# A change to a kernel

A Trainium2 kernel in raw Bass. Each change is traced through the code before it is run; then its result is given, and at the end why.

## The inputs

From the reference program:

~~~python
D_MODEL = 1024
BATCH = 1
SEQ = 512
DEPTH = 2
DEC_BATCH = 8
DEC_SEQ = 4
PAST_LEN = 2048
PAGE_SIZE = 128
H_A = 4
DK_A = 64
DV_A = 128
GATE_RANK = 16
GATE_TAU = 16.0
CHUNK = 64
H_B = 8
P_B = 64
N_B = 64
G_B = 2
CONV_W = 4
D_B = H_B * P_B
CONV_DIM = D_B + 2 * G_B * N_B
POOL_WINDOWS = (2, 4, 8, 16)
POOL_GROUP = 128
D_C = len(POOL_WINDOWS) * POOL_GROUP
POOL_BUF = max(POOL_WINDOWS) - 1
H_D = 8
HD_D = 64
D_D = H_D * HD_D
MOBA_BLOCK = 256
MOBA_TOPK = 3
MOBA_QBLOCK = 32
ROT_DIM = HD_D // 4
ROPE_THETA = 500000.0
N_GROUPS = 4
EXP_PER_GROUP = 8
TOP_FINE = 2
D_EXPERT = 256
D_AB_OUT = H_A * DV_A + D_B
D_CD_OUT = D_C + D_D
DN_ALPHA = (2 * DEPTH) ** 0.25
DN_BETA = (8 * DEPTH) ** -0.25
LN_EPS = 1e-5
RMS_EPS = 1e-6
kernel_name = 'hybrid_gla_ssd_pool_moba_hmoe_step'
~~~

The reference program's inputs, by name, type and shape:

~~~text
x_prompt: float32 [1, 512, 1024]
x_sample: float32 [8, 4, 1024]
state_gla: float32 [8, 4, 64, 128]
state_ssm: float32 [8, 8, 64, 64]
state_conv: float32 [8, 3, 768]
state_pool: float32 [8, 15, 512]
cache_k: float32 [160, 128, 8, 64]
cache_v: float32 [160, 128, 8, 64]
page_table: int32 [8, 16]
ab_w_in: float32 [1024, 2840]
ab_w_gate2: float32 [16, 256]
ab_b_gate: float32 [256]
ab_gla_norm: float32 [128]
ab_conv_w: float32 [4, 768]
ab_conv_b: float32 [768]
ab_dt_bias: float32 [8]
ab_a_log: float32 [8]
ab_d_skip: float32 [8]
ab_ssm_norm: float32 [512]
ab_w_out: float32 [1024, 1024]
cd_w_in: float32 [1024, 2048]
cd_w_pool: float32 [4, 128, 128]
cd_pool_scale: float32 [512]
cd_w_out: float32 [1024, 1024]
moe_w_coarse: float32 [2, 1024, 4]
moe_b_coarse: float32 [2, 4]
moe_w_fine: float32 [2, 4, 1024, 8]
moe_b_fine: float32 [2, 4, 8]
moe_w_gate_up: float32 [2, 4, 8, 1024, 512]
moe_w_down: float32 [2, 4, 8, 256, 1024]
ln_g: float32 [2, 2, 1024]
ln_b: float32 [2, 2, 1024]
~~~

## The kernel

This version passes the check below. Parts that the changes do not touch are left out, as marked.

~~~python
from contextlib import ExitStack
import numpy as np
import concourse.bass as bass
from concourse import mybir
F32 = mybir.dt.float32
I32 = mybir.dt.int32
ALU = mybir.AluOpType
ACT = mybir.ActivationFunctionType
AX = mybir.AxisListType
D = 1024
KD = D // 128
SEQ, NB, NS = 512, 8, 4
NTOK = SEQ + NB * NS
TILES = [(t, 128) for t in range(4)] + [(4, NB * NS)]
ORDER = TILES[4:] + TILES[:4]
# ... lines 16 to 21 left out
NE, SLOT, DE = 32, 64, 256
NPAIR = (NE + (2 * NTOK - NE) // SLOT + 1) // 2
NTILE = 2 * NPAIR
ROWS = 640
# ... lines 26 to 76 left out
class Count:
    def __init__(self, eng, sem):
        self.eng, self.sem, self.n = eng, sem, 0
# ... lines 80 to 87 left out
class Scope(ExitStack):
    used, kept = [], {}
    def __init__(self, nc, name):
        super().__init__()
        self.nc, self.name = nc, name
    def sb(self, name, shape, dt=F32):
        return self.enter_context(self.nc.sbuf_tensor(f"{self.name}_{name}", shape, dt))
    def ps(self, name, cols=512):
        return self.enter_context(self.nc.psum_tensor(f"{self.name}_psum_{name}", [128, cols], F32))
    def sem(self, name):
        if f"{self.name}_{name}" in self.kept:
            return self.kept[f"{self.name}_{name}"]
        sem = self.enter_context(self.nc.semaphore(f"{self.name}_{name}"))
        self.used.append(sem.num)
        return sem
    def block(self):
        return self.enter_context(self.nc.Block())
def tok0(t):
    return 128 * t
def reset_stage(nc):
    nums, Scope.used = sorted(set(Scope.used)), []
    with Scope(nc, "reset") as s:
# ... lines 110 to 120 left out
def sum_in_quarters(nc, out, N, lhsT, rhs):
    w = N // 4
    for k in range(KD):
        for q in range(4):
# ... lines 125 to 136 stand in the diff
            "paired", "gb_in", "added", "dve_steps", "var_in", "root", "mean_in", "normed", "final", "T_in", "T_out"))
        y_in = [s.sem(f"y_in{i}") for i in range(5)]
        stored = s.sem("stored") if out else s.sem("rows_stored")
        block = s.block()
        @block.sync
        def _(sp):
            for t, P in ORDER:
                for k in range(2):
                    row = ROWS * k + tok0(t)
# ... lines 146 to 151 stand in the diff
                    dst = out[0][0, tok0(t):tok0(t) + P, :] if t < 4 else out[1].rearrange("b s d -> (b s) d")
                else:
                    dst = rows[tok0(t):tok0(t) + P, :]
                sp.dma_start(dst, X[:P, t, :]).then_inc(stored, 16)
            sp.wait_ge(stored, 16 * 5)
        @block.gpsimd
        def _(pool):
            for t, P in ORDER:
                pool.wait_ge(y_in[t], 32)
                nc.gpsimd.tensor_tensor(y[t][:P, 0, :], y[t][:P, 0, :], y[t][:P, 1, :], ALU.add).then_inc(paired, 1)
        if xT is not None:
            @block.tensor
            def _(pe):
                for i, (t, P) in enumerate(ORDER):
# ... lines 166 to 168 left out
                    for c in range(KD):
# ... lines 170 to 173 left out
        def _(dve):
# ... lines 175 to 197 left out
            for i in range(6):
                if i < 5:
                    add(i, *ORDER[i])
                if i >= 1:
                    affine(i - 1, *ORDER[i - 1])
                if i < 5:
                    scale(i, *ORDER[i])
        @block.scalar
        def _(act):
            for i in range(6):
                if i < 5:
                    t, P = ORDER[i]
# ... lines 210 to 214 left out
                if xT is not None and i >= 1:
                    t, P = ORDER[i - 1]
                    act.wait_ge(T_in, i)
                    for h in range(2):
                        last = nc.scalar.activation(xT[:, 4 * h:4 * h + 4, tok0(t):tok0(t) + P],
                                                    pt[h][:, :4 * P].rearrange("p (c n) -> p c n", c=4), ACT.Copy)
                    last.then_inc(T_out, 1)
class MixerInputs:
    def __init__(self, A, s):
        self.convst = s.sb("convst", [128, 6, NB * 3])
        self.cw = s.sb("cw", [128, 6, 5])
        self.wgd = s.sb("wgd", [128, KD, 32])
        self.wg2 = s.sb("wg2", [128, 264])
        self.bg = s.sb("bg", [128, 264])
        self.heads = s.sb("heads", [128, 16])
        self.norms = s.sb("norms", [128, 640])
        self.small = [(self.cw[:, :, :], A["conv_taps_T"]),
                      (self.convst[:, :, :], A["conv_state_T"]),
                      (self.wg2[:, :], A["w_gate2_dt"]),
                      (self.bg[:, 0:256], A["ab_b_gate"].partition_broadcast(128)),
                      (self.bg[:, 256:264], A["ab_dt_bias"].partition_broadcast(128)),
                      (self.heads[:, 0:8], A["ab_a_log"].partition_broadcast(128)),
# ... lines 237 to 246 stand in the diff
        xbcP, xbcS = s.sb("xbcP", [128, 6, 3 + SEQ]), s.sb("xbcS", [128, 6, NB, 3 + NS])
# ... lines 248 to 250 left out
        vS, zS, rS = (s.sb(x, [32, 512]) for x in ("vS", "zS", "rS"))
# ... lines 252 to 263 left out
        spare = X[:, :, :].rearrange("p t n -> p (t n)")
# ... lines 265 to 271 stand in the diff
        yo, skip = [yo0, early[:, 0:1024]], [skip, early[:, 1024:1536]]
        z2, r2 = [z20, early[:, 1536:2048]], [r20, early[:, 2048:2560]]
        Qm = logit[:, :, :].rearrange("p t n -> p (t n)")[:, 0:1024].rearrange("p (x b n) -> p x b n", x=4, b=NB)
        Cm = gT[:, 0:512].rearrange("p (g b n) -> p g b n", g=2, b=NB)
        BT = xbcC[:, 4, :]
        ps = [s.ps(f"{i}") for i in range(8)]
        pa, pb, px, pr0, pr1, pc = ps[0:6]
        (summed, by_act, by_dve, dv, ac, gd_in, small_in, const_in, table_in, state_in, norm_in, heads_exp, convolved,
         ends_in, log_in, soft_in, silu_x) = (s.sem(x) for x in (
             "summed", "by_act", "by_dve", "dve_steps", "act_steps", "gates_in", "small_in", "consts_in", "table_in",
             "states_in", "norms_in", "heads_exp", "convolved", "ends_ready", "log_ready", "soft_ready", "silu_x"))
        (based, rowed, crossed, sums_out, exps, later_in, decayed, carried, wexp, weighed, att, masked, upd, states, outs, y_out, o_out,
         o_sq, gated, y_sq, root, final, zmask, old_used, added, new_g, new_s) = (s.sem(x) for x in (
             "based", "rowed", "crossed", "sums_out", "exps", "later_in", "decayed", "carried", "wexp", "weighed", "att", "masked",
             "updated", "states", "outs", "y_out", "o_out", "o_squared", "gated", "y_squared", "root", "final",
             "zmask", "old_used", "added", "new_g", "new_s"))
# ... lines 288 to 293 stand in the diff
        FIRST += [f"{x}{f}{h}" for f in range(2) for x in "qk" for h in range(2)]
        THEN = ["vSp", "zSp", "v0", "vS", "rSp", "zS", "rS", "z0", "r0", "v1", "z1", "r1", "f40", "f41", "v2", "z2",
                "f00", "f01", "r2", "v3", "f10", "f11", "z3", "r3", "f20", "f21", "f30", "f31"]
        NAMES = FIRST + THEN
        ACTS = {n for n in FIRST if n[0] in "xqk" and n[2] == "0"}
        ACTS |= {"zS", "rS"} | {f"{x}{t}" for x in "zr" for t in range(4)} | {f"f{t}0" for t in range(5)}
        NO = {n: i for i, n in enumerate(NAMES)}
        def bank(n):
            i = NO[n]
            return ps[i % 8] if i < len(FIRST) else ps[6 + (i - len(FIRST)) % 2]
        def copied(eng, n):
            acts = n in ACTS
            eng.wait_ge(by_act if acts else by_dve, sum((m in ACTS) == acts for m in NAMES[:NO[n] + 1]))
        def ready(eng, n):
            eng.wait_ge(summed, NO[n] + 1)
# ... lines 309 to 313 left out
        def _(sp):
            pieces = A["ab_w_in"].rearrange("(k p) n -> p k n", p=128)
            def piece(i, a, b):
                sp.dma_start(w[i][:, :, 0:b - a], pieces[:, :, a:b]).then_inc(w_in[i], 16)
            sp.dma_start(I.wgd[:, :, :], A["w_gate_dt"]).then_inc(gd_in, 16)
            for h in range(2):
                sp.dma_start(xT[:, 4 * h:4 * h + 4, :], A["x_T"][:, 4 * h:4 * h + 4, :]).then_inc(tok_in[h], 16)
# ... lines 321 to 324 left out
            sp.dma_start(consts[:, :], A["consts"]).then_inc(const_in, 16)
            piece(2, 0, 512)
            ready(sp, "x21")
# ... lines 328 to 330 left out
            ready(sp, "x51")
# ... lines 332 to 334 left out
            sp.dma_start(row[:, :], A["page_table"].rearrange("b n -> (b n)").unsqueeze(0)).then_inc(late, 16)
            for dst, src in I.late:
                sp.dma_start(dst, src).then_inc(norm_in, 16)
            ready(sp, "k11")
            piece(2, 1024, 1536)
            sp.wait_ge(ends_in, 1)
            sp.dma_start(A["conv_T"], ends[:, :, :]).then_inc(stored, 16)
            sp.wait_ge(new_g, 1)
# ... lines 343 to 348 stand in the diff
            sp.wait_ge(late, 16)
            sp.wait_ge(stored, 16 * 5)
        @block.tensor
        def _(pe):
            mm = nc.tensor.matmul
            def begin(n):
                i = NO[n]
                if i < len(FIRST):
                    if i >= 8:
                        copied(pe, NAMES[i - 8])
                elif i < len(FIRST) + 2:
                    b = 6 + i - len(FIRST)
                    copied(pe, NAMES[max(m for m in range(len(FIRST)) if m % 8 == b)])
                else:
                    copied(pe, NAMES[i - 2])
                return bank(n)
            def gates(h):
                out = begin(f"g{h}")
                for k in range(KD):
# ... lines 368 to 370 left out
                    last = mm(out[32 * q:32 * q + 32, 0:HALF], I.wgd[:, k, :], xT[:, k, HALF * h:HALF * h + HALF],
                              start=(k < 4), stop=(k >= 4), tile_position=(0, 32 * q), skip_group_check=True)
                last.then_inc(summed, 1)
            def feature(n, i, c0):
                for h in range(2):
                    out = begin(f"{n}{h}")
                    for k in range(KD):
                        last = mm(out[:, 0:HALF], w[i][:, k, c0:c0 + 128], xT[:, k, HALF * h:HALF * h + HALF],
                                  start=(k == 0), stop=(k == KD - 1))
                    last.then_inc(summed, 1)
            def logits():
                copied(pe, "g1")
                pe.wait_ge(small_in, 16 * 7)
                for t, P in TILES:
                    out = begin(f"L{t}")
                    mm(out[:P, 0:264], gT[:, tok0(t):tok0(t) + P], I.wg2[:, :], start=True, stop=True).then_inc(summed, 1)
            def rows_of(x, t, i):
                out = begin(f"{x}{t}")
                for k in range(KD):
                    last = mm(out[:, :], xT[:, k, tok0(t):tok0(t) + 128], w[i][:, k, :], start=(k == 0), stop=(k == KD - 1))
# ... lines 391 to 398 left out
            def sample_sum(x, i):
                out = begin(f"{x}S")
                copied(pe, f"{x}Sp")
                mm(out[0:32, :], C("sum4"), part[i][:, :], start=True, stop=True).then_inc(summed, 1)
            def base(i):
# ... lines 404 to 414 left out
                else:
                    pe.wait_ge(states, 2 * (i - 1))
# ... lines 417 to 435 left out
            def rows(i):
# ... lines 437 to 470 left out
            def outputs(i):
                t, P, tk = tile(i)
                vv = v2[t % 2] if t < 4 else vS
                pe.wait_ge(masked, i + 1)
# ... lines 475 to 496 left out
                pe.wait_ge(states, 2 * t + 1)
# ... lines 498 to 541 left out
            pe.wait_ge(w_in[0], 16)
# ... lines 543 to 546 left out
            pe.wait_ge(w_in[1], 16)
            for f in range(3):
                feature(f"x{3 + f}", 1, 128 * f)
            pe.wait_ge(w_in[2], 16)
# ... lines 551 to 553 left out
            pe.wait_ge(w_in[0], 32)
            sample_parts("v", 0)
            pe.wait_ge(w_in[1], 32)
# ... lines 557 to 559 left out
            rows(0)
            sample_sum("v", 0)
            pe.wait_ge(w_in[2], 32)
# ... lines 563 to 573 left out
            for i in range(1, 5):
                base(i)
                rows(i)
# ... lines 577 to 589 left out
                    rows_of("v", 3, 0)
                elif i == 4:
# ... lines 592 to 597 stand in the diff
            go, c = nc.scalar.activation, Count(act, ac)
            def half_of(n, dst, scale=1.0):
                ready(act, n)
# ... lines 601 to 609 left out
            def logs():
                copied(act, "L4")
# ... lines 612 to 614 left out
            def silu_rows(n, dst, after=None):
                ready(act, n)
# ... lines 617 to 620 left out
            def decays(i):
                t, P, tk = tile(i)
                act.wait_ge(based, i + 1)
                b = pa[:, 0:256].rearrange("p (f n) -> p f n", f=2)[:, :, :P]
                go(ecum[i % 2][:P, :], pb[:P, 0:16], ACT.Exp)
                n = 16 if t < 4 else 64
                go(el[:, 0:n], pb[:, 16:16 + n], ACT.Exp).then_inc(sums_out, 1)
                go(eb[:, :, :P], b, ACT.Exp)
                go(enb[:, :, :P], b, ACT.Exp, scale=-1.0)
                go(esuf[:P, :], pa[:P, 256:512], ACT.Exp).then_inc(exps, 1)
                act.wait_ge(rowed, i + 1)
                for half in range(2):
                    last = go(W[:P, 4 * half:4 * half + 4, :P],
                              (pr0, pr1)[half][:P, 0:4 * P].rearrange("p (h n) -> p h n", h=4), ACT.Exp)
                last.then_inc(wexp, 1)
            def square_o(i):
# ... lines 637 to 641 left out
                for h in range(4):
                    src = yo[i % 2][:P, h * 128:(h + 1) * 128] if t == 4 else px[:P, h * 128:(h + 1) * 128]
# ... lines 644 to 652 left out
            def turned(i):
                t, P, tk = tile(i)
                ready(act, f"f{t}0")
                go(xT[:, 0:4, tk], bank(f"f{t}0")[:, :4 * P].rearrange("p (c n) -> p c n", c=4), ACT.Copy).then_inc(by_act, 1)
# ... lines 657 to 699 left out
        def _(dve):
# ... lines 701 to 772 left out
            def mask(i):
                t, P, tk = tile(i)
                dve.wait_ge(att, i + 1)
                V.tensor_tensor(At[:P, :, :P], pr1[:P, :].rearrange("p (h n) -> p h n", h=4)[:, :, :P],
                                C("tri_p" if t < 4 else "tri_s")[:P, :P].unsqueeze(1).to_broadcast([P, 4, P]),
                                ALU.mult).then_inc(masked, 1)
            def advance(i):
                t = SEQNO[i]
                for cc in range(2):
# ... lines 782 to 793 left out
                    last.then_inc(states, 1)
                    dve.wait_ge(states, ch + 1)
            def leave(i):
# ... lines 797 to 808 left out
                V.tensor_tensor(y, y, pc[:P, :], ALU.add).then_inc(y_out, 1)
                if t < 4:
                    copied(dve, f"r{t}")
                    dve.wait_ge(o_sq, i + 1)
                    V.tensor_tensor(o, px[:P, :], r2[t % 2][:P, :], ALU.mult).then_inc(o_out, 1)
# ... lines 814 to 843 left out
            def turned(i):
                t, P, tk = tile(i)
                ready(dve, f"f{t}1")
                V.tensor_copy(xT[:, 4:8, tk], bank(f"f{t}1")[:, :4 * P].rearrange("p (c n) -> p c n", c=4)).then_inc(by_dve, 1)
# ... lines 848 to 936 left out
            for n, pu in enumerate((pa, pb, px, pc)):
# ... lines 938 to 941 left out
            for n, pu in enumerate((pr0, pr1, px, pc)):
# ... lines 943 to 947 left out
            for i in range(1, 5):
# ... lines 949 to 956 left out
                if i == 3:
                    copy("v3", v2[1])
# ... lines 959 to 965 left out
def rank(V, c, dst, val, gt, eq, lt):
# ... lines 967 to 973 left out
    c.step(V.tensor_tensor(gt, gt, eq, ALU.add))
# ... lines 975 to 988 stand in the diff
        self.down_in = [M.sem(f"down_in{i}") for i in range(self.RING)]
        self.w_gu = A["moe_w_gate_up"].rearrange("l g e (p j) f -> (l g e p) (j f)", p=128)
        self.w_dn = A["moe_w_down"].rearrange("l g e (p j) d -> (l g e p) (j d)", p=128)
        self.l = l
    def load_up(self, eng, i, halves=(0, 1)):
        for h in halves:
            part = slice(2048 * h, 2048 * h + 2048)
            for a in range(2):
                row = (self.l * NE + 2 * i + a) * 128
                eng.dma_start(self.wg[2 * (i % self.RING) + a][:, part], self.w_gu[row:row + 128, part])\
                   .then_inc(self.up_in[h][i % self.RING], 16)
    def load_down(self, eng, i):
        for a in range(2):
            row = (self.l * NE + 2 * i + a) * 128
            eng.dma_start(self.wd[2 * (i % self.RING) + a][:, :], self.w_dn[row:row + 128, :])\
               .then_inc(self.down_in[i % self.RING], 16)
    def load(self, eng, i, half_used, multiplied, projected):
        eng.wait_ge(half_used, i - self.RING + 1)
        self.load_up(eng, i, (0,))
        eng.wait_ge(multiplied, i - self.RING + 1)
        self.load_up(eng, i, (1,))
        eng.wait_ge(projected, i - self.RING + 1)
        self.load_down(eng, i)
    def fill(self, eng, pairs):
        for i in pairs:
            self.load_up(eng, i)
            self.load_down(eng, i)
    def rows(self, pool, xd, i, landed):
# ... lines 1017 to 1023 stand in the diff
        st, mv = s.sb("st", [128, 5, 2, 6]), s.sb("mv", [128, 5, 2])
        rstd, nmr = s.sb("rstd", [128, 5]), s.sb("nmr", [128, 5])
        wr, br = s.sb("wr", [128, KD, 36]), s.sb("br", [128, 36])
        gbT, wrg, wrb = s.sb("gbT", [128, 2, KD]), s.sb("wrg", [128, KD, 36]), s.sb("wrb", [128, 72])
# ... lines 1028 to 1041 left out
        to = s.sb("to", [128, 2, NPAIR])
        gate = s.sb("gate", [128, 2, 5])
        free = xT[:, :, :].rearrange("p k n -> p (k n)")
        ohr = free[:, 0:1280].rearrange("p (a n) -> p a n", a=10)
        ci = free[:, 1280:1280 + 30 * NPAIR].rearrange("p (a b n) -> p a b n", a=10, b=3)
        at = 1280 + 30 * NPAIR
        far = free[:, at:at + 320].rearrange("p (a n) -> p a n", a=10)
# ... lines 1049 to 1056 stand in the diff
             "gb_in", "router_in", "summed", "added", "dve_steps", "var_in", "root", "mean_in", "normed", "final",
             "T_in", "T_out", "logits", "logits_copied", "assigned", "ranked", "counted", "positioned", "placed", "tiled",
             "exp_in", "exp_out", "onehots", "destined", "shared", "toks", "told", "blank", "rows_stored", "router_scaled",
             "router_prepared", "prepared_copied"))
        w_in = [s.sem(f"w_in{h}") for h in range(2)]
        x_in = [s.sem(f"x_in{i}") for i in range(5)]
# ... lines 1063 to 1077 stand in the diff
            for i, (t, P) in enumerate(ORDER):
                if i == 4:
                    sp.wait_ge(summed, 10)
                    E.load_up(sp, E.RING - 1)
                sp.wait_ge(final, i + 1)
                sp.dma_start(rows[tok0(t):tok0(t) + P, :], X[:P, t, :]).then_inc(stored, 16)
            E.load_down(sp, E.RING - 1)
            sp.wait_ge(stored, 16 * 5)
        @block.gpsimd
        def _(pool):
            for x in E.xg:
# ... lines 1089 to 1091 left out
            pool.wait_ge(stored, 16 * 5)
            for i in range(2):
                E.rows(pool, rows, i, s.kept[f"e{l}_rows{i}"])
        @block.tensor
# ... lines 1096 to 1104 stand in the diff
                    last = sum_in_quarters(nc, pp[h], 512, lambda k: mixT[:, k, 512:544], lambda k: w[h][:, k, :])
                else:
                    for k in ks:
                        last = nc.tensor.matmul(pp[(2 * i + h) % 3][:P, :], mixT[:, k, tok0(t):tok0(t) + P],
                                                w[h][:, k, :], start=(k == 0), stop=(k == KD - 1))
                if ks[-1] == KD - 1:
                    last.then_inc(summed, 1)
            def prepare():
                pe.wait_ge(scaled, 1)
                last = nc.tensor.matmul(pm[0][:, 0:72], C("ones"), wrb[:, :], start=True, stop=True)
                last.then_inc(prepared, 1)
            def flip(i, h):
                t, P = ORDER[i]
# ... lines 1118 to 1124 left out
            def score(i, h):
                t, P = ORDER[i]
# ... lines 1127 to 1131 left out
                for k in range(4 * h, 4 * h + 4):
                    last = nc.tensor.matmul(pm[i % 2][:P, 0:36], xT[:, k, tok0(t):tok0(t) + P],
                                            wrg[:, k, :], start=(k == 0), stop=(k == KD - 1))
# ... lines 1135 to 1141 left out
                last = nc.tensor.matmul(pr[:, 32 * i:32 * i + 32], C("before"), mine,
                                        start=(i == 0), stop=(i == 4), skip_group_check=True)
# ... lines 1144 to 1151 left out
                    last = nc.tensor.matmul(pm[1][0:32, 0:8], A12[:, i, :], C("ones")[:, 0:8], start=(i == 0), stop=(i == 4))
                last.then_inc(counted, 1)
# ... lines 1154 to 1168 stand in the diff
                    project(i, 1, second)
            flip(4, 0)
            project(4, 1, second[:2])
            score(4, 0)
            project(4, 1, second[2:])
# ... lines 1174 to 1177 left out
            idle_products(nc, C, pp[1], 7)
# ... lines 1179 to 1181 left out
            nc.tensor.matmul(pm[0][:, 0:32], tilesT[:, 0:1].to_broadcast([32, 128]), C("before")[0:32, 0:32],
                             start=True, stop=True)
            nc.tensor.matmul(pm[0][:, 32:64], tilesT[:, 0:1].to_broadcast([32, 128]), C("tri_p")[0:32, 0:32],
                             start=True, stop=True).then_inc(placed, 1)
            idle_products(nc, C, pp[1], 8)
# ... lines 1187 to 1192 left out
            idle_products(nc, C, pp[1], 3)
# ... lines 1194 to 1198 left out
        def _(dve):
            c, V = Count(dve, dv), nc.vector
            lt8 = C("lt8").rearrange("p (n m) -> p n m", n=8)
            def add(i, h):
                t, P = ORDER[i]
                if h == 0:
                    dve.wait_ge(x_in[t], 16)
                dve.wait_ge(summed, 2 * i + h + 1)
                x = X[:P, t, 512 * h:512 * h + 512]
                sums = [(pp[(2 * i + h) % 3][:P, :], x)]
                if t == 4:
                    sums = [(pp[h][32 * q:32 * q + 32, 0:128], x[:, 128 * q:128 * q + 128]) for q in range(4)]
                for f, part in sums:
                    last = V.scalar_tensor_tensor(out=part, in0=part, scalar=ALPHA, in1=f, op0=ALU.mult, op1=ALU.add)
# ... lines 1213 to 1350 left out
            V.tensor_tensor(E.tokof[:, :], to[:, 0, :], to[:, 1, :], ALU.add).then_inc(told, 1)
# ... lines 1352 to 1387 left out
def expert_stage(nc, name, C, E, xT, xd, yd):
# ... lines 1389 to 1391 left out
    with Scope(nc, name) as s:
        wg, wd = E.wg, E.wd
# ... lines 1394 to 1397 left out
        px = [s.ps(f"x{i}") for i in range(2)]
        pg = [s.ps(f"g{i}") for i in range(2)]
        ph = s.ps("h")
        py = [s.ps(f"y{i}") for i in range(2)]
        wx = [s.sem(f"extra_weights{i}") for i in range(NR)]
        xl = [s.sem(f"rows{i}") for i in range(2)]
        ys = [s.sem(f"kept{i}") for i in range(2)]
# ... lines 1405 to 1410 left out
        def _(pool):
            def rows(i):
# ... lines 1413 to 1463 left out
        def _(pe):
# ... lines 1465 to 1473 left out
            def gate_up(i, h):
                if i < main:
                    pe.wait_ge(E.up_in[h][i % NR], 32 * (i // NR + 1))
# ... lines 1477 to 1497 left out
            def down(i):
                if i < main:
                    pe.wait_ge(E.down_in[i % NR], 32 * (i // NR + 1))
# ... lines 1501 to 1545 left out
        def _(act):
            def run(lo, hi):
                copy_x(lo, 0, act, xta)
                for i in range(lo, hi + 1):
# ... lines 1550 to 1559 left out
                    if i < hi:
# ... lines 1561 to 1563 left out
                        nc.scalar.activation(sg, pg[i % 2][:, 0:DE], ACT.Silu).then_inc(sl, 1)
# ... lines 1565 to 1570 left out
        def _(dve):
            def run(lo, hi):
                copy_x(lo, 1, dve, xtd)
                for i in range(lo, hi + 1):
# ... lines 1575 to 1578 left out
                    if i < hi:
# ... lines 1580 to 1582 left out
                        nc.vector.tensor_tensor(hh, sg, pg[i % 2][:, DE:2 * DE], ALU.mult).then_inc(hr, 1)
# ... lines 1584 to 1588 left out
class PageLoads:
    def __init__(self, nc, A, slots, table, kpages, pages, k_in, g_in, v_in):
        self.nc, self.slots, self.table, self.kpages, self.pages = nc, slots, table, kpages, pages
        self.k_in, self.g_in, self.v_in = k_in, g_in, v_in
        self.k_pages = A["cache_kT"]
        self.k_rows = A["cache_kT"].rearrange("n p x -> (n p) x")
        self.v_rows = A["cache_v"].rearrange("n (c r) h d -> (n c) (r h d)", r=4)
    def k_plain(self, sp, n):
        G, pq, slot = n // 4, n % 4, n % 2
        for b in range(2):
            for j in range(4):
                at = (4 * G + b) * NPG + 4 * pq + j
                page = sp.value_load(self.table[0:1, at:at + 1], min_val=0, max_val=self.k_pages.shape[0] - 1)
# ... lines 1602 to 1604 left out
    def k_gather(self, pool, n):
        G, pq, slot = n // 4, n % 4, n % 2
        for b in range(2, 4):
            for j in range(4):
                at = (4 * G + b) * NPG + 4 * pq + j
                pool.indirect_dma_start(out=self.slots[slot][:, b, 512 * j:512 * j + 512], out_offset=None,
                                        in_=self.k_rows,
                                        in_offset=bass.IndirectOffsetOnAxis(ap=self.kpages[:, at:at + 1], axis=0))\
                    .then_inc(self.g_in[slot], 16)
    def v_gather(self, pool, n):
        G, pq, slot = n // 4, n % 4, n % 2
        for b in range(4):
            at = (4 * G + b) * 4 + pq
# ... lines 1618 to 1624 stand in the diff
    S = [flat[:, 2048 * G:2048 * G + 2048] for G in range(2)]
# ... lines 1626 to 1632 stand in the diff
        uP = [s.sb(f"uP{i}", [128, PBUF + SEQ]) for i in range(2)]
        uS = s.sb("uS", [128, 4, NB, PBUF + NS])
# ... lines 1635 to 1649 left out
        part = s.sb("part", [128, 512])
        P = [s.sb(f"P{i}", [128, 2, 512]) for i in range(2)] + [S[1][:, 0:1024].rearrange("p (h n) -> p h n", h=2)]
        PP = [flat[:, 4096:5120].rearrange("p (h n) -> p h n", h=2), S[1][:, 1024:2048].rearrange("p (h n) -> p h n", h=2)]
        PT = [qk[:, 0:4, :].rearrange("p t (r n) -> p (t r) n", r=4), S[0].rearrange("p (r n) -> p r n", n=128)]
        ab, fg = s.ps("ab", 1024), s.ps("fg", 1024)
        bc, bd, be, bh = s.ps("c"), s.ps("d"), s.ps("e"), s.ps("h")
        jb = [ab[:, 0:512], ab[:, 512:1024]]
        bf, bg = fg[:, 0:512], fg[:, 512:1024]
        w_in = [s.sem(f"w_in{i}") for i in range(2)]
        k_in, g_in, v_in = ([s.kept[f"cd_{n}{i}"] for i in range(2)] for n in ("k_in", "g_in", "v_in"))
        small_in, kv_stored, pool_stored = s.sem("small_in"), s.kept["cd_kv_stored"], s.kept["cd_pool_stored"]
        (jobs, evicted, rotated, turned, turned_c, q_built, scored, scored_c, soft_in, exps, own_r, own_T, own_c,
         PT_s, PT_c, v_used, summed, O_w, O_T, O_c, windowed, ended, dv) = (s.sem(x) for x in (
             "jobs", "evicted", "rotated", "turned", "turned_copied", "Q_built", "scored", "scores_copied", "softmax_in",
# ... lines 1664 to 1666 left out
            "p_scored", "p_max", "p_exp", "p_normed", "p_T", "p_T_copied", "p_out", "p_out_copied"))
# ... lines 1668 to 1673 stand in the diff
        rows_of = dict(TILES)
# ... lines 1675 to 1682 left out
        def _(sp):
# ... lines 1684 to 1688 left out
            sp.wait_ge(w_in[0], 16)
# ... lines 1690 to 1698 left out
                freed(n)
                loads.k_plain(sp, n)
# ... lines 1701 to 1706 stand in the diff
            sp.wait_ge(kv_stored, 32)
            sp.wait_ge(pool_stored, 64)
        @block.gpsimd
        def _(pool):
            pool.wait_ge(w_in[0], 16)
# ... lines 1712 to 1722 left out
        def _(pe):
# ... lines 1724 to 1727 left out
            def project(x, t):
                j, r = job_of[x, t], "qkv".index(x) % 2
                if t == "part":
                    pe.wait_ge(w_in[r], 16 if x in "qk" else 32)
                out = bank(j)
                if t == "part":
                    for k2 in range(2):
                        for q in range(4):
                            last = nc.tensor.matmul(out[32 * q:32 * q + 32, :], xT[:, 2 * q + k2, 512:544],
                                                    w[r][:, 2 * q + k2, :], start=(k2 == 0), stop=(k2 == 1),
                                                    tile_position=(0, 32 * q))
                elif t == 4:
                    pe.wait_ge(evicted, job_of[x, "part"] + 1)
                    last = nc.tensor.matmul(out[0:32, :], C("sum4"), part[:, :], start=True, stop=True)
                else:
                    for k in range(KD):
                        last = nc.tensor.matmul(out[:, :], xT[:, k, tok0(t):tok0(t) + 128], w[r][:, k, :],
                                                start=(k == 0), stop=(k == KD - 1))
                last.then_inc(jobs, 1)
            def feature(g, half):
                if (g, half) == (0, 0):
                    pe.wait_ge(w_in[1], 32)
                out = bank(UJ + 2 * g + half)
                for k in range(KD):
                    last = nc.tensor.matmul(out[:, 0:272], w[1][:, k, 128 * g:128 * g + 128],
                                            xT[:, k, 272 * half:272 * half + 272], start=(k == 0), stop=(k == KD - 1))
                last.then_inc(jobs, 1)
            def mix(g):
                pe.wait_ge(windowed, g + 1)
                pe.wait_ge(small_in, 48)
                for half in range(2):
                    out = bank(MJ + 2 * g + half)
                    nc.tensor.matmul(out[:, 0:272], wp[:, g, :], Df[:, g, 272 * half:272 * half + 272],
                                     start=True, stop=True).then_inc(jobs, 1)
# ... lines 1762 to 1970 left out
        def _(act):
            def load(piece, r):
                act.dma_start(w[r][:, :, :], pieces[:, :, 512 * piece:512 * piece + 512]).then_inc(w_in[r], 16)
            def evict(x, t):
                j = job_of[x, t]
                dst = vt if x == "v" else qk
                act.wait_ge(jobs, j + 1)
                if x == "k" and t != "part":
                    act.wait_ge(turned, turn_of["q", t] + 1)
                if t == "part":
                    if x != "q":
                        act.wait_ge(jobs, job_of["qkv"["qkv".index(x) - 1], 4] + 1)
# ... lines 1983 to 1994 left out
            def feature(g, half):
                j = UJ + 2 * g + half
                act.wait_ge(jobs, j + 1)
# ... lines 1998 to 2006 left out
            def mix(g):
                for half in range(2):
                    j = MJ + 2 * g + half
                    act.wait_ge(jobs, j + 1)
                    nc.scalar.activation(mixT[:, g, 272 * half:272 * half + 272], jb[j % 2][:, 0:272], ACT.Copy,
                                         scale=pscale[:, g:g + 1]).then_inc(evicted, 1)
            def exp_rows(G):
                act.wait_ge(soft_in, G + 1)
                nc.scalar.activation(S[G], S[G], ACT.Exp, bias=nb[:, G:G + 1], scale=scale, accum_out=den[:, G, 0:1])
# ... lines 2016 to 2047 left out
                    last = nc.scalar.activation(PP[i % 2][:, h, 0:n], (bd, bh)[h][:, 0:n], ACT.Copy)
                last.then_inc(p_Tc, 1)
# ... lines 2050 to 2057 stand in the diff
            evict("q", 1)
            copy_turned("q", 4)
# ... lines 2060 to 2063 left out
            load(3, 0)
            copy_turned("q", 2)
            evict("k", "part")
# ... lines 2067 to 2075 left out
            load(0, 1)
            copy_turned("k", 2)
            evict("v", "part")
# ... lines 2079 to 2115 left out
        def _(dve):
# ... lines 2117 to 2141 left out
            def copy_scores(n):
                G, pq = n // 4, n % 4
                dve.wait_ge(scored, score_count(n))
                V.tensor_copy(S[G][:, 512 * pq:512 * pq + 512], bd[:, :]).then_inc(scored_c, 1)
# ... lines 2146 to 2221 left out
            def p_place(f):
                dve.wait_ge(p_out, 4 * f + 4)
                dve.wait_ge(jobs, MJ)
                V.tensor_copy(mixT[:, 4 + f, 0:512], bc[:, :]).then_inc(p_outc, 1)
# ... lines 2226 to 2283 left out
IN = ["x_prompt", "x_sample", "state_gla", "state_ssm", "state_conv", "state_pool", "cache_k", "cache_v",
      "page_table", "ab_w_in", "ab_w_gate2", "ab_b_gate", "ab_gla_norm", "ab_conv_w", "ab_conv_b", "ab_dt_bias",
      "ab_a_log", "ab_d_skip", "ab_ssm_norm", "ab_w_out", "cd_w_in", "cd_w_pool", "cd_pool_scale", "cd_w_out",
      "moe_w_coarse", "moe_b_coarse", "moe_w_fine", "moe_b_fine", "moe_w_gate_up", "moe_w_down", "ln_g", "ln_b"]
OUT = [("y_p", (1, SEQ, D)), ("y_s", (NB, NS, D)), ("k_p", (1, SEQ, 8, 64)), ("v_p", (1, SEQ, 8, 64)),
# ... lines 2289 to 2291 left out
def build(nc, A, cols, ncols):
    xd = nc.dram_tensor("token_rows", [NTOK, D], F32).ap()
    xs = nc.dram_tensor("kept_rows", [NTOK, D], F32).ap()
# ... lines 2295 to 2301 stand in the diff
        X = S.sb("X", [128, 5, D])
# ... lines 2303 to 2314 stand in the diff
            return A["x_prompt"][0, tok0(t):tok0(t) + 128, :] if t < 4 else A["x_sample"].rearrange("b s d -> (b s) d")
# ... lines 2316 to 2329 stand in the diff
    import concourse.bass_utils as bass_utils
    nc = bacc.Bacc("TRN2", target_bir_lowering=False, num_devices=1)
    table, cols = constants()
    arrays = {n: np.ascontiguousarray(inputs[n]) for n in IN}
    arrays["consts"] = table
    rows = np.concatenate([arrays["x_prompt"].reshape(SEQ, D), arrays["x_sample"].reshape(NB * NS, D)])
    arrays["x_T"] = np.ascontiguousarray(rows.reshape(NTOK, KD, 128).transpose(2, 1, 0))
# ... lines 2337 to 2339 left out
    gd = np.zeros((D, 32), np.float32)
    gd[:, 0:16], gd[:, 16:24] = arrays["ab_w_in"][:, 1536:1552], arrays["ab_w_in"][:, 2832:2840]
    arrays["w_gate_dt"] = np.ascontiguousarray(gd.reshape(KD, 128, 32).transpose(1, 0, 2))
# ... lines 2343 to 2347 left out
    w_router = np.concatenate([coarse, fine.transpose(0, 2, 1, 3).reshape(2, D, 32)], axis=2)
    arrays["w_router"] = np.ascontiguousarray(w_router.reshape(2, KD, 128, 36).transpose(0, 2, 1, 3))
    arrays["b_router"] = np.concatenate([arrays.pop("moe_b_coarse"), arrays.pop("moe_b_fine").reshape(2, 32)], axis=1)
# ... lines 2351 to 2359 left out
    arrays["ln_T"] = np.ascontiguousarray(np.stack([arrays["ln_g"][:, 0], arrays["ln_b"][:, 0]], axis=1)
                                          .reshape(2, 2, KD, 128).transpose(0, 3, 1, 2))
    A = {}
    feed = {}
    for n, a in arrays.items():
        A[n] = nc.dram_tensor("in_" + n, a.shape, mybir.dt.from_np(a.dtype), kind="ExternalInput").ap()
        feed["in_" + n] = a
    for n, shape in OUT + TURNED:
        A[n] = nc.dram_tensor("out_" + n, shape, F32, kind="ExternalOutput").ap()
    build(nc, A, cols, table.shape[1])
# ... lines 2370 to 2381 left out
~~~

## The check

Each version is built for the chip and then run in the instruction-level simulator with its race detector on. The run must end, and the outputs must be finite and agree with the reference within bounds. A version can fail by a data race, a semaphore race, a deadlock, NaN or inf, wrong values, a read of memory that it has not written, or a refusal by the build. The simulator fills memory that was never written with NaN and refuses most reads of bytes that still belong to an earlier tile.

## Change 1, to the kernel above

~~~diff
--- before.py
+++ after.py
@@ -125,12 +125,12 @@
             last = nc.tensor.matmul(out[32 * q:32 * q + 32, 0:w], lhsT(k), rhs(k)[:, q * w:(q + 1) * w],
                                     start=(k == 0), stop=(k == KD - 1), tile_position=(0, 32 * q))
     return last
-def combine_stage(nc, name, C, X, lng, lnb, y_dram, E, xT=None, rows=None, out=None):
+def combine_stage(nc, name, C, X, lng, lnb, y_dram, E, then=None, xT=None, rows=None, out=None):
     with Scope(nc, name) as s:
         gb = s.sb("gb", [128, 2, D])
         st, mv = s.sb("st", [128, 5, 2, 6]), s.sb("mv", [128, 5, 2])
         rstd, nmr = s.sb("rstd", [128, 5]), s.sb("nmr", [128, 5])
-        y = [w[:, 0:2 * D].rearrange("p (k n) -> p k n", k=2) for w in E.wg[0:5]]
+        y = [w[:, 0:2 * D].rearrange("p (k n) -> p k n", k=2) for w in E.wg[0:4] + E.wd[0:1]]
         if xT is not None:
             pt = [s.ps(f"t{i}") for i in range(2)]
         (paired, gb_in, added, dv, var_in, root, mean_in, normed, final, T_in, T_out) = (s.sem(x) for x in (
@@ -146,6 +146,11 @@
                     sp.dma_start(y[t][:P, k, :], y_dram[row:row + P, :]).then_inc(y_in[t], 16)
             sp.dma_start(gb[:, 0, :], lng.partition_broadcast(128)).then_inc(gb_in, 16)
             sp.dma_start(gb[:, 1, :], lnb.partition_broadcast(128)).then_inc(gb_in, 16)
+            if then:
+                for i in range(2):
+                    sp.dma_start(then[0][i][:, :].rearrange("p (k n) -> p k n", k=KD),
+                                 then[1].rearrange("(k p) n -> p k n", p=128)[:, :, 512 + 512 * i:1024 + 512 * i])\
+                      .then_inc(then[2][i], 16)
             for i, (t, P) in enumerate(ORDER):
                 sp.wait_ge(final, i + 1)
                 if out:
@@ -237,10 +242,10 @@
                       (self.heads[:, 8:16], A["ab_d_skip"].partition_broadcast(128))]
         self.late = [(self.norms[:, 0:128], A["ab_gla_norm"].partition_broadcast(128)),
                      (self.norms[:, 128:640], A["ab_ssm_norm"].partition_broadcast(128))]
-def mixer_ab(nc, A, C, consts, X, xT, pages, kpages, row):
+def mixer_ab(nc, A, C, consts, X, xT, pages, kpages, row, wide, back):
     HALF = NTOK // 2
     with Scope(nc, "ab") as s:
-        w = [s.sb(f"w{i}", [128, KD, 512]) for i in range(3)]
+        w = [x[:, :].rearrange("p (k n) -> p k n", k=KD) for x in wide] + [s.sb("w2", [128, KD, 512])]
         I = MixerInputs(A, s)
         qT, kT = s.sb("qT", [128, 2, NTOK]), s.sb("kT", [128, 2, NTOK])
         logit, soft = s.sb("logit", [128, 5, 264]), s.sb("soft", [128, 5, 264])
@@ -265,7 +270,7 @@
         G0 = spare[:, 0:2048].rearrange("p (f b n) -> p f b n", f=2, b=NB)
         S0 = spare[:, 2048:4096].rearrange("p (b n) -> p b n", b=NB)
         part = [spare[:, 4096 + 512 * i:4608 + 512 * i] for i in range(2)]
-        sq = part[1]
+        sq = s.sb("sq", [128, 512])
         early = xbcP[:, :, :].rearrange("p f n -> p (f n)")
         kendm = early[0:32, 0:2048].rearrange("p (b n) -> p b n", b=NB)
         btokm = early[0:32, 2048:3072].rearrange("p (b n) -> p b n", b=NB)
@@ -288,6 +293,8 @@
         tok_in = [s.sem(f"tokens_in{h}") for h in range(2)]
         w_in = [s.sem(f"w_in{i}") for i in range(3)]
         late, stored = s.kept["late_loaded"], s.kept["ab_stored"]
+        x_in = [s.kept[f"n00_x_in{i}"] for i in range(5)]
+        out_in, projected = [s.kept[f"n00_w_in{i}"] for i in range(2)], s.kept["n00_summed"]
         SEQNO = [4, 0, 1, 2, 3]
         FIRST = ["g0", "g1", "x00", "x01", "x10", "x11", "L0", "L1", "L2", "L3", "L4"]
         FIRST += [f"x{f}{h}" for f in range(2, 6) for h in range(2)]
@@ -343,6 +350,15 @@
             sp.dma_start(A["gla_sT"], G0[:, :, :, :]).then_inc(stored, 16)
             sp.wait_ge(new_s, 1)
             sp.dma_start(A["ssm_sT"], S0[:, :, :]).then_inc(stored, 16)
+            ready(sp, "rS")
+            sp.dma_start(X[0:32, 4, :], back(4)).then_inc(x_in[4], 16)
+            sp.wait_ge(stored, 16 * 3)
+            for t in range(4):
+                sp.dma_start(X[:, t, :], back(t)).then_inc(x_in[t], 16)
+            for h, n in enumerate(("v3", "z3")):
+                ready(sp, n)
+                sp.dma_start(w[h][:, :, :], A["ab_w_out"].rearrange("(k p) n -> p k n", p=128)[:, :, 512 * h:512 * h + 512])\
+                  .then_inc(out_in[h], 16)
             sp.wait_ge(states, 8)
             sp.dma_start(A["gla_pT"], Sg[:, 2, :]).then_inc(stored, 16)
             sp.dma_start(A["ssm_pT"], Ss[:, 2, :]).then_inc(stored, 16)
@@ -592,6 +608,18 @@
                     rows_of("r", 3, 2)
                 flip(i - 1)
                 outputs(i)
+            for h in range(2):
+                pe.wait_ge(out_in[h], 16)
+                pe.wait_ge(states, 7 + h)
+                copied(pe, f"f4{h}")
+                sum_in_quarters(nc, (pa, pb)[h], 512, lambda k: xT[:, k, 512:544], lambda k: w[h][:, k, :])\
+                    .then_inc(projected, 1)
+            pe.wait_ge(masked, 5)
+            for h in range(2):
+                copied(pe, f"f0{h}")
+            for k in range(KD):
+                last = mm(pr1[:, :], xT[:, k, 0:128], w[0][:, k, :], start=(k == 0), stop=(k == KD - 1))
+            last.then_inc(projected, 1)
             flip(4)
         @block.scalar
         def _(act):
@@ -975,14 +1003,14 @@
     c.step(V.tensor_reduce(dst, gt, AX.X, ALU.add))
 class Experts:
     RING = 3
-    def __init__(self, nc, A, M, l):
+    def __init__(self, nc, A, M, l, wide):
         self.tokof = M.sb("tokof", [128, NPAIR], I32)
         self.dest = M.sb("dest", [128, NPAIR], I32)
         self.share = M.sb("share", [128, NPAIR])
         self.widx = M.sb("widx", [128, NTILE - NE], I32)
         self.extra = M.sb("extra", [1, 1], I32)
         self.xg = [M.sb(f"xg{i}", [128, D]) for i in range(2)]
-        self.wg = [M.sb(f"wg{i}", [128, KD * 2 * DE]) for i in range(2 * self.RING)]
+        self.wg = [M.sb(f"wg{i}", [128, KD * 2 * DE]) for i in range(2 * self.RING - 2)] + wide
         self.wd = [M.sb(f"wd{i}", [128, 2 * D]) for i in range(2 * self.RING)]
         self.w_out = [w[:, :].rearrange("p (k n) -> p k n", k=KD) for w in self.wg[-2:]]
         self.up_in = [[M.sem(f"up{h}_in{i}") for i in range(self.RING)] for h in range(2)]
@@ -1017,7 +1045,7 @@
         pool.indirect_dma_start(out=self.xg[i % 2][:, :], out_offset=None, in_=xd,
                                 in_offset=bass.IndirectOffsetOnAxis(ap=self.tokof[:, i:i + 1], axis=0),
                                 bounds_check=NTOK - 1, oob_is_err=False).then_inc(landed, 16)
-def settle_stage(nc, name, C, X, lng, lnb, ln_T, mixT, w_dram, l, w_router, b_router, lg, xT, rows, E, back):
+def settle_stage(nc, name, C, X, lng, lnb, ln_T, mixT, w_dram, l, w_router, b_router, lg, xT, rows, E, back, done):
     with Scope(nc, name) as s:
         gb = E.wd[-1][:, 0:2 * D].rearrange("p (a n) -> p a n", a=2)
         w = E.w_out
@@ -1049,8 +1077,9 @@
         ge = free[:, at + 320:at + 320 + 10 * (NPAIR + 1)].rearrange("p (a n) -> p a n", a=10)
         at += 320 + 10 * (NPAIR + 1)
         big = free[:, at:at + 32 * (NTILE - NE)].rearrange("p (a n) -> p a n", n=32)
-        pp = [s.ps(f"p{i}") for i in range(3)]
+        pp = [s.ps(f"p{i}") for i in range(2)]
         pt = [s.ps(f"t{i}") for i in range(2)]
+        pp = pp + [s.ps("p2")]
         pm, pr = [s.ps(f"m{i}") for i in range(2)], s.ps("r")
         (gb_in, router_in, summed, added, dv, var_in, root, mean_in, normed, final, T_in, T_out, logits, logit_c,
          assigned, ranked, counted, positioned, placed, tiled, ex_in, ex_out, onehots, destined, shared, toks, told, blank, stored, scaled, prepared, prepared_c) = (s.sem(x) for x in (
@@ -1063,15 +1092,12 @@
         block = s.block()
         @block.sync
         def _(sp):
-            sp.dma_start(X[0:32, 4, :], back(4)).then_inc(x_in[4], 16)
-            for h in range(2):
-                sp.dma_start(w[h][:, :, :], w_dram.rearrange("(k p) n -> p k n", p=128)[:, :, 512 * h:512 * h + 512])\
-                  .then_inc(w_in[h], 16)
             sp.dma_start(wr[:, :, :], w_router[l]).then_inc(router_in, 16)
             sp.dma_start(gbT[:, :, :], ln_T).then_inc(router_in, 16)
             sp.dma_start(br[:, :], b_router[l].partition_broadcast(128)).then_inc(router_in, 16)
-            for t in range(4):
-                sp.dma_start(X[:, t, :], back(t)).then_inc(x_in[t], 16)
+            if back:
+                for t, P in ORDER:
+                    sp.dma_start(X[:P, t, :], back(t)).then_inc(x_in[t], 16)
             sp.dma_start(gb[:, 0, :], lng.partition_broadcast(128)).then_inc(gb_in, 16)
             sp.dma_start(gb[:, 1, :], lnb.partition_broadcast(128)).then_inc(gb_in, 16)
             E.fill(sp, range(E.RING - 1))
@@ -1096,9 +1122,10 @@
         def _(pe):
             def project(i, h, ks):
                 t, P = ORDER[i]
+                if 2 * i + h < done:
+                    return
                 if ks[0] == 0:
-                    if i == 0:
-                        pe.wait_ge(w_in[h], 16)
+                    pe.wait_ge(w_in[h], 16)
                     if 2 * i + h >= 3:
                         pe.wait_ge(added, 2 * i + h - 2)
                 if t == 4:
@@ -1154,15 +1181,20 @@
             full, first, second = range(KD), range(KD // 2), range(KD // 2, KD)
             project(0, 0, full)
             project(0, 1, full)
-            prepare()
+            if done < 3:
+                prepare()
             for i in range(1, 5):
                 project(i, 0, first)
+                if done == 3 and i == 1:
+                    project(1, 1, first)
+                    prepare()
                 flip(i - 1, 0)
                 flip(i - 1, 1)
                 project(i, 0, second)
                 score(i - 1, 0)
                 score(i - 1, 1)
-                project(i, 1, first)
+                if done < 3 or i > 1:
+                    project(i, 1, first)
                 if i >= 2:
                     count(i - 2)
                 if i < 4:
@@ -1618,7 +1650,7 @@
             pool.indirect_dma_start(out=self.slots[slot][:, b, :], out_offset=None, in_=self.v_rows,
                                     in_offset=bass.IndirectOffsetOnAxis(ap=self.pages[:, at:at + 1], axis=0))\
                 .then_inc(self.v_in[slot], 16)
-def mixer_cd(nc, A, C, X, xT, pages, kpages, table):
+def mixer_cd(nc, A, C, X, xT, pages, kpages, table, wide):
     mixT = xT
     scale = 64 ** -0.5
     flat = X[:, :, :].rearrange("p t n -> p (t n)")
@@ -1626,7 +1658,7 @@
     Q = flat[:, 4096:5120].rearrange("p (b c n) -> p b c n", b=NB, c=4)
     with Scope(nc, "cd") as s:
         kv = [s.sb(f"kv{i}", [128, 4, 2048]) for i in range(2)]
-        w = [s.sb(f"w{i}", [128, KD, 512]) for i in range(2)]
+        w = [x[:, :].rearrange("p (k n) -> p k n", k=KD) for x in wide]
         vt = s.sb("vt", [128, 5, 512])
         qkT = s.sb("qkT", [128, KD, NTOK])
         qk = s.sb("qk", [128, 5, 512])
@@ -1668,6 +1700,7 @@
         loads = PageLoads(nc, A, kv, table, kpages, pages, k_in, g_in, v_in)
         UJ, MJ = 18, 26
         pieces = A["cd_w_in"].rearrange("(k p) n -> p k n", p=128)
+        w_out, out_in = A["cd_w_out"].rearrange("(k p) n -> p k n", p=128), [s.kept[f"n10_w_in{i}"] for i in range(2)]
         order = [4, 0, 1, 2, 3]
         turn_of = {("q", t): i for i, t in enumerate(order)} | {("k", t): 5 + i for i, t in enumerate(order)}
         job_of = {(x, t): 6 * n + i for n, x in enumerate("qkv") for i, t in enumerate(["part", 0, 4, 1, 2, 3])}
@@ -1701,6 +1734,10 @@
             sp.wait_ge(evicted, 18)
             sp.dma_start(A["v_p"][0].rearrange("(t p) h d -> p t (h d)", p=128), vt[:, 0:4, :]).then_inc(pool_stored, 16)
             sp.dma_start(A["v_s"].rearrange("b s h d -> (b s) (h d)"), vt[0:32, 4, :]).then_inc(pool_stored, 16)
+            sp.wait_ge(jobs, MJ)
+            sp.dma_start(w[1][:, :, :], w_out[:, :, 512:1024]).then_inc(out_in[1], 16)
+            sp.wait_ge(jobs, MJ + 8)
+            sp.dma_start(w[0][:, :, :], w_out[:, :, 0:512]).then_inc(out_in[0], 16)
             sp.wait_ge(ended, 1)
             sp.dma_start(A["pool_pT"], tails[:, :, :]).then_inc(pool_stored, 16)
             sp.dma_start(A["pool_sT"], newS[:, :, :]).then_inc(pool_stored, 16)
@@ -2050,8 +2087,6 @@
             def p_pass(i):
                 p_exp_rows(i)
                 p_copy(i - 1)
-            load(1, 0)
-            load(2, 1)
             evict("q", "part")
             evict("q", 0)
             evict("q", 4)
@@ -2295,7 +2330,9 @@
     yd = nc.dram_tensor("expert_rows", [2 * ROWS, D], F32).ap()
     names = [f"{n}_stored" for n in ("ab", "n11")] + ["late_loaded"]
     names += [f"cd_{n}{i}" for n in ("k_in", "g_in", "v_in") for i in range(2)] + ["cd_kv_stored", "cd_pool_stored"]
+    names += [f"cd_w_in{i}" for i in range(2)] + [f"n00_x_in{i}" for i in range(5)]
     for l in range(2):
+        names += [f"n{l}0_w_in{i}" for i in range(2)] + [f"n{l}0_summed"]
         names += [f"e{l}_{n}{i}" for n in ("rows", "kept") for i in range(2)] + [f"e{l}_extra_weights{i}" for i in range(3)] + [f"n{l}1_y_in{i}" for i in range(5)]
     Scope.used, Scope.kept = [], {n: nc.alloc_semaphore(n) for n in names}
     with Scope(nc, "top") as S:
@@ -2303,12 +2340,12 @@
         consts = S.sb("consts", [128, ncols])
         xT = S.sb("xT", [128, KD, NTOK])
         lg = S.sb("lg", [128, 5, 36])
+        wide = [S.sb(f"wide{i}", [128, KD * 512]) for i in range(2)]
         def C(name):
             return consts[:, cols[name][0]:cols[name][1]]
         pages = S.sb("pages", [128, NB * NPG // 4], I32)
         kpages = S.sb("kpages", [128, NB * NPG], I32)
         table = S.sb("table", [1, NB * NPG], I32)
-        mixer_ab(nc, A, C, consts, X, xT, pages, kpages, table)
         def rows_at(l, t):
             if l:
                 return xs[tok0(t):tok0(t) + TILES[t][1], :]
@@ -2316,14 +2353,18 @@
         for l in range(2):
             if l == 1:
                 reset_stage(nc)
-                mixer_cd(nc, A, C, X, xT, pages, kpages, table)
+                mixer_cd(nc, A, C, X, xT, pages, kpages, table, wide)
+            else:
+                mixer_ab(nc, A, C, consts, X, xT, pages, kpages, table, wide, lambda t: rows_at(0, t))
             reset_stage(nc)
             with Scope(nc, f"m{l}") as M:
-                E = Experts(nc, A, M, l)
+                E = Experts(nc, A, M, l, wide)
                 settle_stage(nc, f"n{l}0", C, X, A["ln_g"][l, 0], A["ln_b"][l, 0], A["ln_T"][l], xT, A["cd_w_out" if l else "ab_w_out"],
-                             l, A["w_router"], A["b_router"], lg, xT, xd, E, lambda t: rows_at(l, t))
+                             l, A["w_router"], A["b_router"], lg, xT, xd, E,
+                             None if l == 0 else lambda t: rows_at(l, t), 0 if l else 3)
                 expert_stage(nc, f"e{l}", C, E, xT, xd, yd)
                 combine_stage(nc, f"n{l}1", C, X, A["ln_g"][l, 1], A["ln_b"][l, 1], yd, E,
+                              then=None if l else (wide, A["cd_w_in"], [Scope.kept[f"cd_w_in{i}"] for i in range(2)]),
                               xT=None if l else xT, rows=None if l else xs, out=(A["y_p"], A["y_s"]) if l else None)
 def kernel(**inputs):
     import concourse.bacc as bacc
~~~

### Trace

1. The hunks in order.
- `combine_stage`: new `then`; `y[4]` moves from `E.wg[4]` to `E.wd[0]`; SP starts two DMAs into `then[0][i]`, incrementing `then[2][i]`.
- `mixer_ab`: `w[0]` and `w[1]` become views of `wide`; `sq` leaves `part[1]` for its own buffer.
- `mixer_ab` takes kept semaphores `n00_x_in*`, `n00_w_in*`, `n00_summed`. SP loads X and `ab_w_out` early. PE makes three projections into `pa`, `pb`, `pr1`.
- `Experts.wg`: four own buffers plus `wide`.
- `settle_stage`: PSUM order is p0, p1, t0, t1, p2; loads move out; `done` skips projections.
- `mixer_cd`: `w` is `wide`; ACT loses two loads; SP loads `cd_w_out`.
- `build`: more kept names, `wide` in the top scope, calls reordered.

2. Combine, shapes and slots. `wide` is [128, 4096] and `wg` was [128, 8*2*256] = [128, 4096], so they match. `E.wd[0]` is [128, 2048], exactly `2 * D`. The y tiles use wg[0..3] and wd[0]; the prefetch uses wg[4] and wg[5]. These are disjoint. Moving `y[4]` is what frees wg[4].

3. The prefetched pieces. i=0 takes columns 512:1024 into w[0], and i=1 takes 1024:1536 into w[1]. The removed ACT calls `load(1, 0)` and `load(2, 1)` used `512 * piece`, giving the same columns. In scope "cd", `s.sem("w_in0")` finds kept `cd_w_in0`. Such names never enter `used`, so `reset_stage`, which takes its numbers from `Scope.used`, does not list them. PE waits for 16 for q and k, then 32 after `load(3, 0)` and `load(0, 1)`. The counts hold, and memory in flight belongs to the top scope.

4. Does the early load of X[0:32, 4] hit live scratch? Tile 4 is flat columns 4096:5120, which is `part[0]` and `part[1]`. Their readers are the `sample_sum` matmuls vS, zS and rS. SP waits `ready(sp, "rS")`, and rS follows vS and zS in `NAMES`; matmuls complete in program order by the Trainium skill's TensorE page. `sq` would have been the later user, and it now has its own bytes. That closes tile 4.

5. Tiles 0 to 3 cover G0 (0:2048) and S0 (2048:4096). Stores so far on `stored` are conv_T, gla_sT and ssm_sT: 48 in all. `sp.wait_ge(stored, 16 * 3)` therefore needs every increment of all three, which the Trainium skill's DMA page requires for data landed. gla_pT and ssm_pT come later, bringing the final value to 80 = 16*5. `new_g` and `new_s` precede the stores, so the final scratch values are complete before replacement. No intermediate count is relied on.

6. Is w[0] still read when `ab_w_out` arrives? v uses w[0], z uses w[1]. The tile-3 products v3 and z3 are the last of each, and SP waits for their `summed` counts. r3 reads w[2]. PE waits `out_in[h]` ≥ 16 before using either half. Could SP and PE block each other? SP waits z3, which PE issues in trip i=4, before its new wait. SP's earlier waits are for earlier products and states stored. No printed edge goes back.

7. The new matmuls' inputs. For h=0 the loop reads all eight k of `xT[:, k, 512:544]`, yet `copied(pe, "f40")` covers only the ACT half, channels 0:4. Is f41, copied by DVE, ordered? `begin` waits for `NAMES[i - 2]`: v2 waits f40 and z2 waits f41. PE issues z2 before this point, so both halves are already known to be written. For tile 0 the code waits f00 and f01 explicitly. The apparent gap closes on `copied(pe, NAMES[i - 2])`.

8. The new matmuls' banks. The scope gives `pa, pb, px, pr0, pr1, pc = ps[0:6]`, hence allocation positions 0, 1, 4 for pa, pb, pr1. PE waits states 7 and 8, the two final chunks: four prompt tiles times two. The lines tying each chunk to pa or pb are left out. Where visible, base work also gates itself on `states`. For pr1, `mask(i)` reads it and increments `masked`; the fifth mask satisfies `masked` ≥ 5. The printed lines of `leave` use px and pc; f30 and f31 use banks 6 and 7. No printed later reader of the three banks exists.

9. Settle's view. Allocation order p0, p1, t0, t1, p2 places p2 at position 4, matching pr1. Projection number `2*i+h` uses `% 3`: 0 to p0, 1 to p1, 2 to p2. Layer 0 supplies exactly these: sample halves in quarters with w=128 and tile 0's first half. DVE's first waits are summed ≥ 1, 2, 3, and the kept semaphore already has three increments. The seven remaining projections bring it to 10, which is what SP waits for before overwriting `wide` by `load_up(2)`. Data is carried between differently named PSUM tensors; these are physical bytes that PE wrote, with the stage boundary between. The lines of `reset_stage` are partly left out.

10. Settle loop with done=3. (0,0), (0,1), (1,0) return. At i=1, `project(1, 1, first)` waits `w_in[1]` and `added` ≥ 1, then takes bank p0. DVE can reach that add from summed ≥ 1 and `x_in[4]`. `prepare()` uses pm[0], another bank. `flip(0)`, `score(0)`, then `project(1, 1, second)` completes number 3 once; the old first-half call is skipped. At i=2, numbers 4 and 5 wait `added` 2 and 3. At i=4, number 9 waits 7. No doubled or missing half.

11. Layer 1. `done` is 0, so the old order remains, and X is loaded in settle from `back`. The output weights come from cd: SP waits `jobs` ≥ 26, all features (UJ 18 to 25), before w[1]. It waits ≥ 34, all eight mix products, before w[0], whose v projections ended at job 17. Possible aliases of w in left-out lines cannot be judged. Each half lands under `n10_w_in{h}`, which PE waits for. SP's remaining `ended` and stores follow; nothing printed makes mix depend on them.

12. Names and order in `build`. `rows_at` is defined before the loop, and its lambda reaches `mixer_ab` with `rows_at(0, t)`. The kept names include x_in, both layers' w_in and summed. `n10_x_in*` remains ordinary, starting and used only there.

13. Space. `wide` replaces two equal buffers in ab, cd and Experts, so those totals stay equal. Only `sq` adds 512*4 = 2048 bytes per partition in ab. That scope's total cannot be formed from the printed lines.

14. Weighing. No fault follows from printed lines. The riskiest access is DVE's layer-0 read of projections produced in ab's PSUM. It closes on `pp = pp + [s.ps("p2")]` restoring the bank match and on the three `projected` increments. Residual risk lies in hidden users of pa, pb and w, and in ab's extra 2 KiB. The forecast is a pass.

Verdict before the run: it passes the check (chance of passing: 77 in 100).

### Result

The version read memory that it had not written, or went out of bounds.

~~~text
RuntimeError: Attempt to read data for psum tensor n00_psum_p0 (id: 9) accessed memory that's potentially conflicting with
  - ab_psum_0 (line 96, 
~~~

## Trying a fix

The message, cut after "line 96,", says that a read through `n00_psum_p0` met bytes still belonging to `ab_psum_0`. In `mixer_ab`, `pa` is `ps[0]`, that tensor; the first new `sum_in_quarters` writes it. `settle_stage` allocates its own p0, and with `done` at 3 `project` returns before writing it. DVE's first `add` is let through by the carried `summed` and `x_in[4]` counts, then reads `pp[0]`. Reordering `pp` matches addresses, not owners. Banks p1 and p2 repeat the slip with `pb` and `pr1`. The repair needs one tensor per carried bank, open across both stages. The top scope cannot hold them, because `mixer_cd` needs all eight banks; a scope opened before `mixer_ab` and closed after layer 0's settling can. `wide` and `X` are already shared.

~~~diff
--- before.py
+++ after.py
@@ -243,5 +243,5 @@
         self.late = [(self.norms[:, 0:128], A["ab_gla_norm"].partition_broadcast(128)),
                      (self.norms[:, 128:640], A["ab_ssm_norm"].partition_broadcast(128))]
-def mixer_ab(nc, A, C, consts, X, xT, pages, kpages, row, wide, back):
+def mixer_ab(nc, A, C, consts, X, xT, pages, kpages, row, wide, back, held):
     HALF = NTOK // 2
     with Scope(nc, "ab") as s:
@@ -280,5 +280,6 @@
         Cm = gT[:, 0:512].rearrange("p (g b n) -> p g b n", g=2, b=NB)
         BT = xbcC[:, 4, :]
-        ps = [s.ps(f"{i}") for i in range(8)]
+        own = [s.ps(f"{i}") for i in range(5)]
+        ps = held[0:2] + own[0:2] + held[2:3] + own[2:5]
         pa, pb, px, pr0, pr1, pc = ps[0:6]
         (summed, by_act, by_dve, dv, ac, gd_in, small_in, const_in, table_in, state_in, norm_in, heads_exp, convolved,
@@ -1046,5 +1047,5 @@
                                 in_offset=bass.IndirectOffsetOnAxis(ap=self.tokof[:, i:i + 1], axis=0),
                                 bounds_check=NTOK - 1, oob_is_err=False).then_inc(landed, 16)
-def settle_stage(nc, name, C, X, lng, lnb, ln_T, mixT, w_dram, l, w_router, b_router, lg, xT, rows, E, back, done):
+def settle_stage(nc, name, C, X, lng, lnb, ln_T, mixT, w_dram, l, w_router, b_router, lg, xT, rows, E, back, done, held):
     with Scope(nc, name) as s:
         gb = E.wd[-1][:, 0:2 * D].rearrange("p (a n) -> p a n", a=2)
@@ -1078,7 +1079,6 @@
         at += 320 + 10 * (NPAIR + 1)
         big = free[:, at:at + 32 * (NTILE - NE)].rearrange("p (a n) -> p a n", n=32)
-        pp = [s.ps(f"p{i}") for i in range(2)]
+        pp = held or [s.ps(f"p{i}") for i in range(3)]
         pt = [s.ps(f"t{i}") for i in range(2)]
-        pp = pp + [s.ps("p2")]
         pm, pr = [s.ps(f"m{i}") for i in range(2)], s.ps("r")
         (gb_in, router_in, summed, added, dv, var_in, root, mean_in, normed, final, T_in, T_out, logits, logit_c,
@@ -2352,9 +2352,11 @@
             return A["x_prompt"][0, tok0(t):tok0(t) + 128, :] if t < 4 else A["x_sample"].rearrange("b s d -> (b s) d")
         for l in range(2):
+            carry, held = Scope(nc, "carry"), None
             if l == 1:
                 reset_stage(nc)
                 mixer_cd(nc, A, C, X, xT, pages, kpages, table, wide)
             else:
-                mixer_ab(nc, A, C, consts, X, xT, pages, kpages, table, wide, lambda t: rows_at(0, t))
+                held = [carry.ps(f"{i}") for i in range(3)]
+                mixer_ab(nc, A, C, consts, X, xT, pages, kpages, table, wide, lambda t: rows_at(0, t), held)
             reset_stage(nc)
             with Scope(nc, f"m{l}") as M:
@@ -2362,5 +2364,6 @@
                 settle_stage(nc, f"n{l}0", C, X, A["ln_g"][l, 0], A["ln_b"][l, 0], A["ln_T"][l], xT, A["cd_w_out" if l else "ab_w_out"],
                              l, A["w_router"], A["b_router"], lg, xT, xd, E,
-                             None if l == 0 else lambda t: rows_at(l, t), 0 if l else 3)
+                             None if l == 0 else lambda t: rows_at(l, t), 0 if l else 3, held)
+                carry.close()
                 expert_stage(nc, f"e{l}", C, E, xT, xd, yd)
                 combine_stage(nc, f"n{l}1", C, X, A["ln_g"][l, 1], A["ln_b"][l, 1], yd, E,
~~~

PE and DVE now name the same three tensors, so the read meets its own bytes. `mixer_ab` holds 3 + 5 banks and layer 0's `settle_stage` 3 + 2 + 2 + 1, both eight; layer 1 allocates afresh. The three are closed before the expert stage. The list order in `ps` keeps every `bank(n)` index. Risks are closing a PSUM scope inside the still-open `M` scope, and a later fault that this read hid; both seem modest. Chance of passing: 80 in 100.

The patched version passed the check.

The run confirms that one tensor for each carried bank, open through layer 0's settling, ends the ownership fault, and that closing those tensors inside the open `M` scope is accepted; it was not run on a chip. The patch ends the refusal and adds no wait. The engines do the same work in the same order, so it quiets the check rather than mending a fault that a chip would likely meet. All three early projections stay; only the reordering of `pp` goes, its purpose met by sharing. The hunks were not tested singly.

## Why change 1 failed

The rule is in the stated check: the simulator refuses most reads of bytes that still belong to an earlier tile. Before the change, settle's own `project` wrote every bank of `pp` before the DVE's `add` read it, so the writer and the reader always used the same tensor.

For a chip, the banks appear to coincide by position (0, 1, 4), and the Trainium skill's PSUM page says data persists even across executes. Likely only the checker objects there. With shared tensors the result no longer rests on that coincidence of allocation order.

The trace in hindsight. Step 9 went wrong. It saw "Data is carried between differently named PSUM tensors" and accepted it because "these are physical bytes that PE wrote, with the stage boundary between". Matching addresses were taken as enough, although the check's own text speaks of bytes that belong to an earlier tile. The printed `Scope.ps`, which returns `self.enter_context(self.nc.psum_tensor(...))`, showed that each scope makes its own tensors.

Step 14 named this very access as the riskiest, then closed it on `pp = pp + [s.ps("p2")]`. That line only aligns banks and gives no ownership. The patched version drops it.

Step 7 holds on `copied(pe, NAMES[i - 2])` and on the waits for f00 and f01, and step 5 on the count of 48 for `stored`.

To carry over. When a change lets a later stage read on-chip results that an earlier scope produced, check that the tensor object that was written is also the one read, and that it stays allocated until the read. An equal address does not satisfy a simulator that tracks which tensor owns the bytes.
